# A change to a kernel

A Trainium2 kernel in Tile. Each change is traced through the code before it is run; then its result is given, and at the end why.

## The inputs

From the reference program:

~~~python
D_MODEL = 1024
BATCH = 1
SEQ = 1024
DEPTH = 1
EPS = 1e-6
CHUNK = 128
GM_GROUPS = 8
GM_GROUP_DIM = 64
GM_WIDTH = GM_GROUPS * GM_GROUP_DIM
WINDOW = 128
Q_HEADS = 8
KV_HEADS = 2
Q_PER_KV = Q_HEADS // KV_HEADS
HEAD_DIM = 64
ATTN_WIDTH = Q_HEADS * HEAD_DIM
KV_WIDTH = KV_HEADS * HEAD_DIM
REL_BUCKETS = 32
REL_MAX_EXACT = REL_BUCKETS // 2
REL_MAX_DIST = 128
N_GROUPS_MOE = 4
EXPERTS_PER_GROUP = 4
N_EXPERTS = N_GROUPS_MOE * EXPERTS_PER_GROUP
TOP_K = 2
EXPERT_FF = 512
MASK_VALUE = -1e30
SPLIT_SIZES = (GM_WIDTH, GM_WIDTH, ATTN_WIDTH, KV_WIDTH, KV_WIDTH, D_MODEL, D_MODEL)
SPLIT_POINTS = tuple(int(v) for v in np.cumsum(SPLIT_SIZES)[:-1])
IN_WIDTH = int(sum(SPLIT_SIZES))
kernel_name = "hybrid_gmlp_swa_sink_hiermoe_block"
_drawn_inputs = setup_inputs
def setup_inputs(seed: int = 0) -> dict:
    key = jax.random.key(seed)
    ks = jax.random.split(key, 20)
    f32 = jnp.float32
    nrm = lambda k, shape, scale: jax.random.normal(k, shape, f32) * scale
    L = DEPTH
    return {
        "x": jax.random.normal(ks[0], (BATCH, SEQ, D_MODEL), f32),
        "attn_norm_g": 1.0 + nrm(ks[1], (L, D_MODEL), 0.02),
        "w_in": nrm(ks[2], (L, D_MODEL, IN_WIDTH), D_MODEL ** -0.5),
        "gm_v_norm_g": 1.0 + nrm(ks[3], (L, GM_WIDTH), 0.02),
        "gm_w_spatial": nrm(ks[4], (L, GM_GROUPS, CHUNK, CHUNK), CHUNK ** -0.5),
        "gm_b_spatial": 1.0 + nrm(ks[5], (L, GM_GROUPS, CHUNK), 0.02),
        "attn_sinks": nrm(ks[6], (L, Q_HEADS), 0.5),
        "rel_bias": nrm(ks[7], (REL_BUCKETS, Q_HEADS), 0.5),
        "w_proj_a": nrm(ks[8], (L, GM_WIDTH, D_MODEL), GM_WIDTH ** -0.5),
        "w_proj_b": nrm(ks[9], (L, ATTN_WIDTH, D_MODEL), ATTN_WIDTH ** -0.5),
        "w_out": nrm(ks[10], (L, D_MODEL, D_MODEL), D_MODEL ** -0.5),
        "ffn_norm_g": 1.0 + nrm(ks[11], (L, D_MODEL), 0.02),
        "router_group_w": nrm(ks[12], (L, D_MODEL, N_GROUPS_MOE), D_MODEL ** -0.5),
        "router_group_b": nrm(ks[13], (L, N_GROUPS_MOE), 0.01),
        "router_expert_w": nrm(ks[14], (L, N_GROUPS_MOE, D_MODEL, EXPERTS_PER_GROUP), D_MODEL ** -0.5),
        "router_expert_b": nrm(ks[15], (L, N_GROUPS_MOE, EXPERTS_PER_GROUP), 0.01),
        "expert_w_gate": nrm(ks[16], (L, N_EXPERTS, D_MODEL, EXPERT_FF), D_MODEL ** -0.5),
        "expert_w_up": nrm(ks[17], (L, N_EXPERTS, D_MODEL, EXPERT_FF), D_MODEL ** -0.5),
        "expert_w_down": nrm(ks[18], (L, N_EXPERTS, EXPERT_FF, D_MODEL), EXPERT_FF ** -0.5),
        "final_norm_g": 1.0 + nrm(ks[19], (D_MODEL,), 0.02),
    }
def setup_inputs(seed=0):
    import zlib
    import numpy as np
    out = dict(_drawn_inputs(seed))
    spreads = {}
    factors = {'attn_norm_g': 2.819,
     'gm_v_norm_g': 25.859,
     'gm_b_spatial': 14.624,
     'attn_sinks': 49.842,
     'router_group_b': 42.664,
     'router_expert_b': 64.0,
     'final_norm_g': 8.038,
     'ffn_norm_g': 8.0}
    for name, (base, spread) in spreads.items():
        noise = np.random.default_rng([zlib.crc32(name.encode()), seed]).standard_normal(out[name].shape)
        drawn = base * np.exp(spread * noise) if base else spread * noise
        out[name] = __import__('jax').numpy.asarray(drawn.astype(out[name].dtype))
    for name, factor in factors.items():
        out[name] = (out[name] * factor).astype(out[name].dtype)
    return out
~~~

## The kernel

This version passes the check below. Parts that the changes do not touch are left out, as marked.

~~~python
import math
from contextlib import ExitStack
import concourse.bass as bass
import concourse.tile as tile
from concourse import mybir
from concourse._compat import with_exitstack
from concourse.masks import make_identity
F32 = mybir.dt.float32
F32R = mybir.dt.float32r
BF16 = mybir.dt.bfloat16
I32 = mybir.dt.int32
AF = mybir.ActivationFunctionType
# ... lines 13 to 16 left out
P = 128
H = P // 2
S = 1024
D = 1024
KT = D // P
NT = S // P
HT = 4
HS = HT * P
NH = 8
HD = 64
GM = 512
NG = 8
NE = 16
NGRP = 4
FF = 512
FK = FF // P
EPS = 1e-6
NEG = -1e30
CAP = S
XW = D + 8
NOWHERE = 1 << 20
C_U, C_V, C_Q, C_K, C_VV, C_GA, C_GB = 0, 512, 1024, 1536, 1664, 1792, 2816
# ... lines 39 to 52 stand in the diff
WARM = 32
WARM_ROUTE = 20
# ... lines 55 to 64 stand in the diff
    return bass.AP(tensor=ap.tensor, offset=ap.offset + offset, ap=dims)
@with_exitstack
def kernel_body(
    ctx: ExitStack,
    tc: tile.TileContext,
    x: bass.AP,
    attn_norm_g: bass.AP,
    w_in: bass.AP,
    gm_v_norm_g: bass.AP,
    gm_w_spatial: bass.AP,
    gm_b_spatial: bass.AP,
    attn_sinks: bass.AP,
    rel_bias: bass.AP,
    w_proj_a: bass.AP,
    w_proj_b: bass.AP,
    w_out: bass.AP,
    ffn_norm_g: bass.AP,
# ... lines 82 to 94 left out
):
# ... lines 96 to 107 left out
    h_d = dram.tile([S, D], F32, name="h_d")
    bias_1 = dram.tile([NH, 384], F32, name="bias_1")
    bias_d = dram.tile([NH, P, 384], F32, name="bias_d")
    const = ctx.enter_context(tc.tile_pool(name="const", bufs=1))
    small = ctx.enter_context(tc.tile_pool(name="small", bufs=2))
    rawp = ctx.enter_context(tc.tile_pool(name="rawp", bufs=3))
    ringp = ctx.enter_context(tc.tile_pool(name="ringp", bufs=5))
    t4 = ctx.enter_context(tc.tile_pool(name="t4", bufs=6))
    slots = ctx.enter_context(tc.tile_pool(name="slots", bufs=12))
    ps = ctx.enter_context(tc.tile_pool(name="ps", bufs=1, space=PSUM))
    def tmp4(shape, dt, name):
        t = t4.tile([P, XW], F32, tag="t4", name=name)
# ... lines 120 to 133 left out
        return slots.tile(shape, dt, tag="s8", name=name)
# ... lines 135 to 142 left out
    def split_hi_lo(hi, lo, src, scale=None):
        if scale is None:
            nc.scalar.activation(hi, src, AF.Copy)
            return nc.vector.tensor_tensor(lo, src, hi, ALU.subtract)
        nc.scalar.activation(hi, src, AF.Copy, scale=scale)
        return nc.vector.scalar_tensor_tensor(lo, src, scale, hi, ALU.mult, ALU.subtract)
    def raw_granule(name, srcs):
        raw = rawp.tile([P, 1024], F32, tag="raw", name=f"raw_{name}")
        for view, src in srcs:
            nc.sync.dma_start(view(raw), src)
        return raw
    def granule(name, srcs, lo=nc.vector, raw=None):
        if raw is None:
            raw = raw_granule(name, srcs)
        w = ringp.tile([P, 2, 1024], F32R, tag="w", name=f"w_{name}")
        nc.scalar.activation(w[:, 0, :], raw, AF.Copy)
        lo.tensor_tensor(w[:, 1, :], raw, w[:, 0, :], ALU.subtract)
        return w
    def mm3(acc, lhi, llo, rhi, rlo, start, stop):
        nc.tensor.matmul(acc, lhi, rhi, start=start, stop=False)
        nc.tensor.matmul(acc, lhi, rlo, start=False, stop=False)
        return nc.tensor.matmul(acc, llo, rhi, start=False, stop=stop)
    def keep_warm(bank, n):
        warm = bank("ps_warm")
        for _ in range(n):
# ... lines 168 to 185 left out
        for _ in rsqrt_steps(*args):
# ... lines 187 to 190 left out
            first_rows_of.append(
                nc.values_load(
                    base_i[0:1, p : p + 1], engines=[mybir.EngineType.SP],
                    min_val=0, max_val=(NE - 1) * CAP,
                )
            )
        return first_rows_of[p]
    class Granules:
        def __init__(self):
            self.raw = {}
            self.split_tiles = []
        def srcs(self, g):
            p, k = divmod(g, 12)
            if k < KT:
                rows = bass.ds(first_row(p) + k * P, P)
                return [(lambda r: r[:, 0:FF], wg[rows, :]), (lambda r: r[:, FF : 2 * FF], wu[rows, :])]
            return [(lambda r: r, wd[bass.ds(first_row(p) // 2 + (k - KT) * P, P), :])]
# ... lines 208 to 217 stand in the diff
            elif at == "early":
                raw = early[0][:, 1, :]
            else:
                bufs = 2 if at == "raw" else 1
                raw = moe.tile([P, XW], F32, tag=at, bufs=bufs, name=f"raw_e{g}")[:, 0:1024]
            for view, src in self.srcs(g):
                nc.sync.dma_start(view(raw), src)
# ... lines 225 to 255 stand in the diff
            self.load_others(g)
    granules = Granules()
    early = []
    region = ExitStack()
    def load_consts():
        nat = tmp4([(NGRP + 1) * KT, 640], F32, "nat")
        for g in range(NGRP):
            nc.gpsimd.dma_start(
                nat[g * KT : (g + 1) * KT, 0:512],
                router_expert_w[0, g].rearrange("(k p) e -> k (p e)", p=P),
            )
        nc.gpsimd.dma_start(
            nat[NGRP * KT :, 0:512], router_group_w[0].rearrange("(k p) g -> k (p g)", p=P)
        )
        nc.gpsimd.dma_start(nat[0:KT, 512:640], ffn_norm_g[0].rearrange("(k p) -> k p", p=P))
        nc.gpsimd.dma_start(nat[KT : KT + NG, 512:640], gm_b_spatial[0])
        nc.gpsimd.dma_start(sinks, attn_sinks[0].partition_broadcast(P))
# ... lines 273 to 278 left out
    def setup_consts(nat):
# ... lines 280 to 288 left out
        nc.vector.tensor_copy(g2T, turned[:, 0:KT])
        nc.vector.tensor_copy(bsT, turned[:, KT : KT + NG])
        by_e = pt[:, 0 : 4 * rows].rearrange("p (e x) -> p e x", x=rows)
        for g in range(NGRP + 1):
            at = (g + 1) % (NGRP + 1) * 4
            nc.vector.tensor_tensor(
                rw[:, :, at : at + 4],
                by_e[:, :, g * KT : (g + 1) * KT].rearrange("p e k -> p k e"),
                g2T[:, :, None].to_broadcast([P, KT, 4]), ALU.mult,
# ... lines 298 to 317 left out
    g2T = const.tile([P, KT], F32, name="g2T")
# ... lines 319 to 322 left out
    moe = None
    own = islot = cnt_i = dup_i = dup2_i = start_i = base_i = most_i = rank_at = None
    with ExitStack() as dctx:
# ... lines 326 to 350 left out
        def setup_ws(hf):
            wsT = slot8([P, 2, NG, P], F32R, f"wsT_{hf}")
            for hh in range(2):
# ... lines 354 to 365 left out
                split_hi_lo(
# ... lines 367 to 370 left out
        def load_gB(src, name):
            g = tmp4([P, D], F32, name)
            nc.scalar.dma_start(g, src.partition_broadcast(P))
            return g
        def proj_T(acc, w, xh):
            for k in range(KT):
                mm3(
# ... lines 378 to 383 left out
        def col_granule(name, c0, raw=None):
            return granule(name, col_srcs(c0), raw=raw)[:].rearrange("p s (k c) -> p s k c", c=P)
# ... lines 386 to 391 left out
        def q_granule(hf, i, raw):
            w = ringp.tile([P, 2, 1024], F32R, tag="w", name=f"w_q{i}_{hf}")
            for g in range(2):
                src = raw[:].rearrange("p (k g c d) -> p k g c d", k=2, g=2, d=HD)[:, :, g]
                parts = w[:].rearrange("p s (k c g d) -> p s k c g d", k=2, g=2, d=HD)[:, :, :, :, g]
                split_hi_lo(parts[:, 0], parts[:, 1], src)
# ... lines 398 to 408 left out
        def proj_rows(acc, lhi, llo, gs):
            for k in range(KT):
                g = gs[k // 2]
                mm3(acc, lhi(k), llo(k), g[:, 0, k % 2, :], g[:, 1, k % 2, :], k == 0, k == KT - 1)
        def normed_rows(hf):
# ... lines 414 to 418 left out
            def load(i):
                xts[i] = tmp4([P, D], F32, f"x_{n0 + i}")
                return nc.sync.dma_start(xts[i], x[(n0 + i) * P : (n0 + i + 1) * P, :])
            def rstd_steps(i):
                n = n0 + i
                xns[i] = tmp4([P, D], F32, f"xn_{n}")
# ... lines 425 to 427 left out
                yield nc.vector.tensor_scalar(ms, ssq, 1.0 / D, EPS, ALU.mult, ALU.add)
                rstds[i] = small.tile([P, 1], F32, tag="rstd", name=f"n1_{n}_rstd")
                yield from rsqrt_steps(rstds[i][:], ms[:], 1, f"n1_{n}")
            def scale(i, gB1):
                nc.vector.scalar_tensor_tensor(xns[i], xts[i], rstds[i], gB1, ALU.mult, ALU.mult)
            def transposed(i):
                for q in range(2):
# ... lines 435 to 440 left out
                    split_hi_lo(
                        xh[0][q][sl], xh[1][q][sl], pt[:].rearrange("p (k t) -> p k t", t=P)
                    )
            return xh, load, rstd_steps, scale, transposed
# ... lines 445 to 448 left out
        def gmlp_v(hf, xh, gmg):
            vln = [slot8([P, HT, GM], F32R, f"vln{i}_{hf}") for i in range(2)]
            accs, acts = {}, []
            def products(i, gs, j):
                t = slice(i * P, (i + 1) * P)
                if j == 0:
                    accs[i] = ps_mm(f"ps_gv_{hf}_{i}")
                for a, b in ((0, 0), (1, 0), (0, 1)):
                    for k in (2 * j, 2 * j + 1):
                        nc.tensor.matmul(
                            accs[i], xh[a][k // 4][:, k % 4, t], gs[j][:, b, k % 2, :],
                            start=k + a + b == 0, stop=k == KT - 1 and b == 1,
                        )
            def normed(i):
                gv = tmp2(f"gv_{hf}_{i}")
                acts.append(nc.scalar.activation(gv, accs[i], AF.Gelu_apprx_tanh))
# ... lines 465 to 472 left out
                nc.vector.scalar_tensor_tensor(gv, gv, mv[:, 0:1], gmg, ALU.subtract, ALU.mult)
                split_hi_lo(vln[0][:, i, :], vln[1][:, i, :], gv, scale=rs[:, 0:1])
# ... lines 475 to 478 left out
        def first_input():
# ... lines 480 to 484 left out
            ):
                keep_warm(ps_sc, WARM)
                xh, load, rstd_steps, scale, transposed = normed_rows(0)
# ... lines 488 to 493 left out
                scale(0, gB1)
# ... lines 495 to 502 left out
                scale(1, gB1)
# ... lines 504 to 511 left out
                scale(2, gB1)
# ... lines 513 to 516 left out
                for i in range(1, HT):
# ... lines 518 to 522 left out
                    if i == 1:
                        run(rstd_steps(3))
                        scale(3, gB1)
# ... lines 526 to 529 left out
        def second_input():
            xh, load, rstd_steps, scale, transposed = normed_rows(1)
            load(0)
            gB1 = load_gB(attn_norm_g[0], "gB1_1")
            for i in range(HT):
                run(rstd_steps(i))
                scale(i, gB1)
# ... lines 537 to 548 left out
        def half(hf, xh, vln, first):
# ... lines 550 to 553 left out
            if hf > 0:
                for t in (*k2, *klo):
                    nc.scalar.activation(t[:, 0:P], t[:, 4 * P : 5 * P], AF.Copy)
                nc.scalar.activation(vt[:, 0], vt[:, 4], AF.Copy)
            raws, nat, of_bias = first or ({}, None, None)
            w = col_granule(f"k_{hf}", C_K, raws.get("k"))
# ... lines 560 to 564 left out
            for g in range(2):
                gp = halves[g]
                nc.scalar.activation(k2[g][gp, P : 5 * P], acc[gp], AF.Copy)
                nc.vector.tensor_tensor(
                    klo[g][gp, P : 5 * P], acc[gp], k2[g][gp, P : 5 * P], ALU.subtract
                )
                nc.scalar.activation(k2[g][halves[1 - g], P : 5 * P], acc[gp], AF.Copy)
            w = col_granule(f"v_{hf}", C_VV, raws.get("v"))
# ... lines 573 to 575 left out
            nc.scalar.activation(vT, acc, AF.Copy)
            def values():
# ... lines 578 to 580 left out
                for g in range(2):
                    split_hi_lo(
# ... lines 583 to 585 left out
            accs = [ps_mm(f"ps_q{c}_{hf}") for c in range(4)]
            gs = [q_granule(hf, i, q_load(hf, i)) for i in range(4)]
            def queries(c, k):
                w, pc = gs[k // 2], slice(c * P, (c + 1) * P)
                return mm3(
                    accs[c], w[:, 0, k % 2, pc], w[:, 1, k % 2, pc],
# ... lines 592 to 598 left out
            for c in range(4):
                for k in (KT - 2, KT - 1):
                    last = queries(c, k)
                for g in range(2):
                    lo = split_hi_lo(
                        qS[g][halves[g], c, :], qS[g][halves[1 - g], c, :], accs[c][halves[g]],
                        scale=HD ** -0.5,
# ... lines 606 to 613 left out
            for g2 in range(NG // 2):
                pp = ps_mm(f"ps_sv_{hf}_{g2}")
                for j in range(2):
                    g = 2 * g2 + j
                    dsl = slice(g * HD, (g + 1) * HD)
                    mm3(
# ... lines 620 to 631 left out
            for i in range(HT):
# ... lines 633 to 637 left out
                gu = tmp2(f"gu_{hf}_{i}")
                nc.scalar.activation(gu, acc, AF.Gelu_apprx_tanh)
                nc.vector.tensor_tensor(sv[:, i, :], sv[:, i, :], gu, ALU.mult)
# ... lines 641 to 644 left out
                split_hi_lo(aT[0][sl], aT[1][sl], pt[:].rearrange("p (k t) -> p k t", t=P))
            mg = [slot8([P, 4, HS], F32, f"mg{i}_{hf}") for i in range(2)]
            bT = [slot8([P, 4, HS], F32R, f"bT{i}_{hf}") for i in range(2)]
            def attn_probs(i, g):
# ... lines 649 to 656 left out
                for j in range(2):
# ... lines 658 to 662 left out
                    for c2 in range(2):
                        c = 2 * j + c2
                        h = 4 * g + c
                        nc.vector.tensor_tensor_reduce(
                            out=sc[:, c, 0:kw], in0=pp[:, c2 * 256 : c2 * 256 + kw],
                            in1=bias[:, h, b0 : b0 + kw], scale=-1.0, scalar=nsinks[:, h : h + 1],
                            op0=ALU.add, op1=ALU.min, accum_out=nm[:, c : c + 1],
                        )
                        nc.scalar.activation(
                            sc[:, c, 0:kw], sc[:, c, 0:kw], AF.Exp, bias=nm[:, c : c + 1], scale=-1.0,
# ... lines 673 to 685 left out
            def attn_values(i, g, sc):
# ... lines 687 to 690 left out
                for kb in range(nk):
# ... lines 692 to 697 left out
                    split_hi_lo(pT[:, 0, :], pT[:, 1, :], pt)
                    vb = i + kb + (2 - nk)
                    for part in range(2):
                        nc.tensor.matmul(
                            pv, vt[:, vb, g, :], pT[:, part, :],
                            start=kb + part == 0, stop=kb == nk - 1 and part == 1,
# ... lines 704 to 706 left out
                nc.scalar.activation(b, pv[other], AF.Copy)
                nc.vector.tensor_tensor(b, pv[gp], b, ALU.add)
                split_hi_lo(bT[0][gp, :, tiles[i]], bT[1][gp, :, tiles[i]], b)
            def gate(br, j, c_gate):
# ... lines 711 to 714 left out
                return th, nc.scalar.activation(th, acc, AF.Tanh, scale=0.5)
            def proj(br, j, wp, srcT):
                acc = ps_mm(f"ps_p{br}{j}_{hf}")
                pc = slice((j % 2) * P, (j % 2 + 1) * P)
                for k in range(4):
                    mm3(
# ... lines 721 to 724 left out
            def wp_granule(br, j):
                cs = slice(j * P, (j + 2) * P)
                if br == "a":
                    srcs = [(lambda r: r[:].rearrange("p (k c) -> p k c", c=2 * P),
                             w_proj_a[:, cs].rearrange("(k p) c -> p k c", p=P))]
                else:
                    srcs = [
                        (lambda r, g=g: r[g * HD : (g + 1) * HD, :].rearrange("p (k c) -> p k c", c=2 * P),
                         w_proj_b[g * 256 : (g + 1) * 256, cs].rearrange("(k p) c -> p k c", p=HD))
# ... lines 734 to 753 left out
            for j in range(KT):
# ... lines 755 to 763 left out
                for i in range(HT):
                    split_hi_lo(ms[i][:, 0, j, :], ms[i][:, 1, j, :], dst[:, tiles[i]], scale=0.5)
            if hf == 1:
                nonlocal moe
                dctx.close()
                moe = ctx.enter_context(tc.tile_pool(name="moe", bufs=2))
                t2_pool.append(moe)
                setup_moe()
            hs = [slot8([P, 2, D], F32, f"h{i}_{hf}") for i in range(2)]
# ... lines 773 to 777 left out
            for nh in range(2):
                gs = row_granules(f"wo{nh}_{hf}_", w_out, nh * 512)
                if hf == 1 and nh == 0:
                    early.append(slot8([P, 2, D], F32, "early"))
                    for g in range(9):
                        granules.load(g)
                for i in range(HT):
# ... lines 785 to 791 left out
                    if hf == 1:
                        for g in SPLIT_AT[nh][i]:
                            granules.split(g)
# ... lines 795 to 801 left out
                    if last and i == HT - 1:
                        granules.high(7)
# ... lines 804 to 838 left out
        def logits(n, nh, h, ssq):
            junk = tmp2(f"junk_{n}_{nh}")
            nc.scalar.activation(junk, h, AF.Square, accum_out=ssq)
# ... lines 842 to 844 left out
            hT = tmp2(f"hT_{n}_{nh}")
            nc.scalar.activation(hT, pt, AF.Copy)
            pl = ps_sc(f"ps_l_{n}_{nh}")
            for k in range(4):
                nc.tensor.matmul(
                    pl[:, 0:20], hT[:, k * P : (k + 1) * P], rw[:, 4 * nh + k, :],
# ... lines 851 to 875 left out
        def place(i, hl, oh):
            if i == 0:
                xlate.extend(ps_mm(f"ps_late_{nh}") for nh in range(2))
            for nh in range(2):
                cs = slice(nh * 512, (nh + 1) * 512)
                for j in range(2):
                    nc.tensor.matmul(
                        xlate[nh], oh, hl[:, j, cs], start=(i + j == 0), stop=(i + j == len(LATE))
                    )
        def route(n, hs, ssq, lg, lg_first, pl):
            T = len(hs)
            if n == LATE[0]:
                xearly.append(early[0][:, 0, :])
                nc.gpsimd.dma_start(xearly[0], xs_d[0:P, 0:D])
# ... lines 890 to 893 left out
            yield nc.vector.tensor_scalar(ms, ms, 1.0 / D, EPS, ALU.mult, ALU.add)
# ... lines 895 to 901 left out
            for i, h in enumerate(hs):
                row, r = tmp4([P, XW], F32, f"row_{n + i}"), rstd[:, i : i + 1]
                rows.append(row)
                if n + i in LATE:
                    hl = slot8([P, 2, D], F32R, f"hl_{n + i}")
                    nc.scalar.activation(hl[:, 0, :], h, AF.Copy, scale=r)
                nc.scalar.activation(row[:, 0:D], h, AF.Copy, scale=r)
                if n + i in LATE:
                    oh = moe.tile([P, 256], F32, tag="hid", name=f"place_{n}")[:, 0:P].bitcast(F32R)
                    late.append((hl, oh))
                    for nh in range(2):
                        cs = slice(nh * 512, (nh + 1) * 512)
                        nc.gpsimd.tensor_tensor(hl[:, 1, cs], row[:, cs], hl[:, 0, cs], ALU.subtract)
                nc.gpsimd.tensor_copy(row[:, D + 4 : D + 5].bitcast(I32), ids[:, n + i : n + i + 1])
                nc.gpsimd.memset(row[:, D + 5 : XW], 0.0)
# ... lines 917 to 971 left out
            def weights():
                yield nc.vector.tensor_tensor(
                    ge, gl, gm[:, :, None].to_broadcast([P, T, 4]), ALU.subtract
                )
                nc.scalar.activation(ge, ge, AF.Exp)
                expert_onehot(0, oh1)
                yield
                yield nc.vector.tensor_tensor(dv, v2, v1, ALU.subtract)
                yield nc.vector.tensor_tensor(dv, dv, gohw, ALU.mult)
                yield nc.vector.tensor_reduce(
                    e2, dv[:].rearrange("p (t g) -> p t g", g=4), AX.X, ALU.add
                )
                nc.scalar.activation(e2, e2, AF.Exp)
                yield nc.vector.tensor_reduce(gsum, ge, AX.X, ALU.add)
            yield from take_turns(ranks(), weights())
# ... lines 987 to 1008 left out
            def row_weights():
# ... lines 1010 to 1017 left out
                for i in range(T):
                    yield nc.vector.tensor_reduce(
                        rows[i][:, D : D + 4], cw[:, 0, i].rearrange("p (g e) -> p e g", e=4),
# ... lines 1021 to 1035 left out
        def clear_queues(j):
            if j == 0:
                zero = tmp4([P, XW], F32, "zero")
                nc.gpsimd.memset(zero, 0.0)
                nc.gpsimd.memset(zero[:, D + 4 : D + 5].bitcast(I32), NOWHERE)
# ... lines 1041 to 1057 left out
        for nh in range(2):
            cs = slice(nh * 512, (nh + 1) * 512)
            nc.vector.tensor_tensor(xearly[0][:, cs], xlate[nh], xearly[0][:, cs], ALU.add)
    def order_experts():
# ... lines 1062 to 1071 left out
        nc.vector.scalar_tensor_tensor(key, cnt, float(NE * CAP), ebase, ALU.mult, ALU.subtract)
# ... lines 1073 to 1078 left out
        at = square_tile("at")
        nc.vector.tensor_tensor(at, inner(rank), outer(rank_at), ALU.is_equal)
        base = moe.tile([P, NE], F32, tag="base", bufs=1, name="base")
        nc.vector.tensor_tensor(big, at, inner(ebase), ALU.mult)
# ... lines 1083 to 1085 left out
        nc.vector.tensor_tensor(big, at, inner(cnt), ALU.mult)
# ... lines 1087 to 1091 left out
        nc.vector.tensor_reduce(
            own[:, 2:NE], at[:, 2:NE].rearrange("p a (g e) -> p a e g", e=4), AX.X, ALU.add
# ... lines 1094 to 1096 left out
    def place_tables(ps, base):
# ... lines 1098 to 1107 left out
        nc.vector.tensor_tensor(dup, up, cn, ALU.subtract)
# ... lines 1109 to 1117 left out
    def transpose_x(xt, name, first=4, meta_src=None, xT=None):
        if xT is None:
            xT = slot8([P, 2, KT, P], F32R, f"xT_{name}")
        meta = moe.tile([P, 8], F32, tag="meta", bufs=4, name=f"meta_{name}")
        if meta_src is None:
            nc.gpsimd.tensor_copy(meta, xt[:, D:XW])
        else:
            nc.sync.dma_start(meta, meta_src)
        pts = []
        for q in range(2):
            pt = ps_tp(f"ps_xT_{name}_{q}")
            for k in range(4):
                nc.tensor.transpose(
                    pt[:, k * P : (k + 1) * P], xt[:, (4 * q + k) * P : (4 * q + k + 1) * P], ident
                )
            pts.append(pt[:].rearrange("p (k t) -> p k t", t=P))
        pieces = [(0, first), (first, 4), (4, 8)] if first < 4 else [(0, 4), (4, 8)]
        for k0, k1 in pieces:
            split_hi_lo(
                xT[:, 0, k0:k1, :], xT[:, 1, k0:k1, :], pts[k0 // 4][:, k0 % 4 : k0 % 4 + k1 - k0, :]
            )
# ... lines 1139 to 1151 stand in the diff
    def expert_tile(
        xT, meta, e, dup, name, at=None, keep=False, bank=ps_mm, bank_T=ps_sc, accs=None, done=0
    ):
        at = at or (lambda step: None)
        dn = granules.split_tiles[12 * e + KT : 12 * e + 12]
        hT = moe.tile([P, 2, FK, P], F32R, tag="hT", bufs=1, name=f"hT_{name}")
        accs = accs or [bank(f"ps_gu_{name}_{f}") for f in range(2)]
        gate_up = gate_up_of(xT, e, accs)
        def hidden(f):
            hid = moe.tile([P, 256], F32, tag="hid", name=f"hid_{name}_{f}")
            nc.scalar.activation(hid, accs[f][:, 0:256], AF.Silu)
            nc.vector.tensor_tensor(hid, hid, accs[f][:, 256:512], ALU.mult)
            return hid
        def hidden_T(f, hid):
            pt = bank_T(f"ps_hT_{name}_{f}")
            for k in range(2):
                nc.tensor.transpose(pt[:, k * P : (k + 1) * P], hid[:, k * P : (k + 1) * P], ident)
            ks = slice(2 * f, 2 * f + 2)
            split_hi_lo(
                hT[:, 0, ks, :], hT[:, 1, ks, :], pt[:, 0 : 2 * P].rearrange("p (k t) -> p k t", t=P)
            )
        for k in range(4):
# ... lines 1174 to 1176 left out
            at(("k", k))
        for k in range(4, KT):
            gate_up(0, k)
            if k % 2:
                at(("f0", k))
        hid0 = hidden(0)
        gate_up(1, 4)
        gate_up(1, 5)
        at(("f1", 5))
        hidden_T(0, hid0)
        gate_up(1, 6)
        gate_up(1, 7)
        hid1 = hidden(1)
        cw, parts = moe.tile([P, 1], F32, tag="cw", name=f"cw_{name}"), small.tile([P, 4], F32, tag="es")
        nc.vector.tensor_tensor_reduce(
            out=parts, in0=meta[:, 0:4], in1=own[:, e, :], scale=1.0, scalar=0.0,
            op0=ALU.mult, op1=ALU.add, accum_out=cw,
        )
        at(("f1", 7))
        ys = [bank(f"ps_y_{name}_{nh}") for nh in range(2)]
        def down(k):
            order = [(nh, i) for nh in range(2) for i in range(3)]
            if k == 0:
                order.sort(key=lambda o: o[1] == 2)
# ... lines 1201 to 1207 stand in the diff
        hidden_T(1, hid1)
        at(("y", 0))
        down(1)
        at(("y", 1))
        down(2)
        at(("y", 2))
        down(3)
        idx = meta[:, 4:5].bitcast(I32)
        if keep:
            return ys, cw
        yt = moe.tile([P, XW], F32, tag="yt", bufs=1, name=f"yt_{name}")[:, 0:D]
        nc.scalar.activation(yt[:, 0:512], ys[0], AF.Copy, scale=cw)
        nc.scalar.activation(yt[:, 512:D], ys[1], AF.Copy, scale=cw)
        if dup is not None:
            idx_t = moe.tile([P, 1], I32, tag="idx", name=f"idx_{name}")
            nc.gpsimd.tensor_tensor(idx_t, idx, dup, ALU.add)
            idx = idx_t[:]
        nc.gpsimd.indirect_dma_start(
            out=h_d[:], out_offset=bass.IndirectOffsetOnAxis(ap=idx, axis=0),
            in_=yt, in_offset=None, bounds_check=S - 1, oob_is_err=False, compute_op=ALU.add,
        )
    def first_rows(e):
        return load_x(xs_d[bass.ds(first_row(e), P), :], f"{e}", xt_first)
    def last_rows(e):
        n = nc.values_load(cnt_i[0:1, e : e + 1], min_val=0, max_val=S)
        start = nc.values_load(
            start_i[0:1, e : e + 1], engines=[mybir.EngineType.SP],
            min_val=0, max_val=NE * CAP - P,
        )
        meta = moe.tile([P, 8], F32, tag="meta2", bufs=1, name=f"meta2_{e}")
        for part in (slice(0, H), slice(H, P)):
            nc.sync.dma_start(meta[part], xs_d[bass.ds(start + H, H), D:XW], cond=n > P)
        xt = xt_last
        nc.sync.dma_start(xt[H:P], xs_d[bass.ds(start + H, H), :], cond=n > P)
        both = n > (P if e == NE - 1 else P + H)
        nc.sync.dma_start(xt[0:H], xs_d[bass.ds(start, H), :], cond=both)
# ... lines 1244 to 1250 stand in the diff
        for k in range(KT):
            nc.tensor.transpose(pt[:, k * H : (k + 1) * H], xt[lo, k * P : (k + 1) * P], ident[lo, lo])
        xT = xT[:, 0]
        ptk = pt[:].rearrange("p (k t) -> p k t", t=H)
        for ks in (slice(0, 2), slice(2, KT)):
            split_hi_lo(xT[:, ks, hi], xT[:, ks, lo], ptk[:, ks, :])
        fill(0)
        cw = moe.tile([P, 1], F32, tag="cw", name=f"cw_{name}")
        parts = small.tile([P, 4], F32, tag="es", name=f"own_{name}")
        nc.vector.tensor_tensor_reduce(
            out=parts, in0=meta[:, 0:4], in1=own[:, e, :], scale=1.0, scalar=0.0,
            op0=ALU.mult, op1=ALU.add, accum_out=cw,
        )
        idx = moe.tile([P, 1], I32, tag="idx", name=f"idx_{name}")
        nc.gpsimd.tensor_tensor(idx, meta[:, 4:5].bitcast(I32), dup2_i[:, e : e + 1], ALU.add)
        hT = moe.tile([P, 2, FK, P], F32R, tag="hT", bufs=1, name=f"hT_{name}")[:, 0]
        accs = [ps_sc(f"ps_gu_{name}_{f}") for f in range(2)]
# ... lines 1268 to 1274 stand in the diff
            low = tmp2(f"low_{name}_{f}")[hi]
            nc.scalar.activation(low, accs[f][lo], AF.Copy)
            hid = moe.tile([P, 256], F32, tag="hid", name=f"hid_{name}_{f}")[hi]
            nc.vector.tensor_tensor(hid, accs[f][hi, 0:256], low[:, 0:256], ALU.add)
            nc.scalar.activation(hid, hid, AF.Silu)
            nc.vector.tensor_tensor(low[:, 256:512], accs[f][hi, 256:512], low[:, 256:512], ALU.add)
            nc.vector.tensor_tensor(hid, hid, low[:, 256:512], ALU.mult)
            return hid
        def hidden_T(f, hid):
            pt = ps_tp(f"ps_hT_{name}_{f}")[:, 0:P]
            for k in range(2):
                nc.tensor.transpose(
                    pt[:, k * H : (k + 1) * H], hid[:, k * P : (k + 1) * P], ident[hi, hi]
                )
            ks = slice(2 * f, 2 * f + 2)
            split_hi_lo(hT[:, ks, hi], hT[:, ks, lo], pt.rearrange("p (k t) -> p k t", t=H))
        def down(k):
# ... lines 1292 to 1298 stand in the diff
            gate_up(0, k)
        hid0 = hidden(0)
        for k in range(KT - 1):
            gate_up(1, k)
        hidden_T(0, hid0)
        gate_up(1, KT - 1)
        hid1 = hidden(1)
        fill(1)
        ys = [ps_sc(f"ps_y_{name}_{nh}") for nh in range(2)]
        down(0)
        hidden_T(1, hid1)
        for k in range(1, FK):
            down(k)
        yt = moe.tile([P, XW], F32, tag="yt", bufs=1, name=f"yt_{name}")[hi, 0:D]
        for nh in range(2):
            cs = slice(nh * 512, (nh + 1) * 512)
            low = tmp2(f"ylow_{name}_{nh}")[hi]
            nc.scalar.activation(low, ys[nh][lo], AF.Copy, scale=cw[lo])
            nc.vector.scalar_tensor_tensor(yt[:, cs], ys[nh][hi], cw[hi], low, ALU.mult, ALU.add)
# ... lines 1318 to 1322 left out
        tc.mark_branch_hint_location(label, hint=stays, engines=[mybir.EngineType.PE])
    def last_tile(e, n, xlast, mlast, fill):
        banks = {"bank": ps_sc, "bank_T": ps_tp}
        xT = xT_last
        def beside(step):
            if step == ("f1", 7):
                fill(1)
        with tc.If(n > P, label=f"more{e}") as more:
            with tc.If(n <= P + H) as few:
                half_tile(xlast, xT, mlast, e, f"{e}h", fill)
            with few.Else():
                xl, ml = transpose_x(xlast, f"{e}l", 4, None, xT)
                fill(0)
                expert_tile(xl, ml, e, dup_i[:, e : e + 1], f"{e}l", beside, **banks)
        with more.Else():
            fill(0)
# ... lines 1339 to 1363 stand in the diff
        for f in range(2):
            hid = moe.tile([P, 256], F32, tag="hid", name=f"hid_{name}_{f}")
            nc.scalar.activation(hid, accs[f][:, 0:256], AF.Silu)
            nc.vector.tensor_tensor(hid, hid, accs[f][:, 256:512], ALU.mult)
            pt = ps_tp(f"ps_hT_{name}_{f}")
            for k in range(2):
                nc.tensor.transpose(pt[:, k * P : (k + 1) * P], hid[:, k * P : (k + 1) * P], ident)
            ks = slice(2 * f, 2 * f + 2)
            split_hi_lo(
                hT[:, 0, ks, :], hT[:, 1, ks, :], pt[:, 0 : 2 * P].rearrange("p (k t) -> p k t", t=P)
            )
        cw = moe.tile([P, 1], F32, tag="cw", name=f"cw_{name}")
        parts = small.tile([P, 4], F32, tag="es", name=f"own_{name}")
        nc.vector.tensor_tensor_reduce(
            out=parts, in0=meta[:, 0:4], in1=own_p, scale=1.0, scalar=0.0,
            op0=ALU.mult, op1=ALU.add, accum_out=cw,
        )
        ys = [ps_sc(f"ps_y_{name}_{nh}") for nh in range(2)]
        for k in range(FK):
# ... lines 1383 to 1389 stand in the diff
        nc.gpsimd.indirect_dma_start(
            out=h_d[:], out_offset=bass.IndirectOffsetOnAxis(ap=meta[:, 4:5].bitcast(I32), axis=0),
            in_=yt, in_offset=None, bounds_check=S - 1, oob_is_err=False, compute_op=ALU.add,
        )
    def middle_tiles():
        tables = dram.tile([2, NE], I32, name="tables")
        nc.sync.dma_start(tables[0:1, :], cnt_i[0:1, :])
        nc.sync.dma_start(tables[1:2, :], base_i[0:1, :])
        with tc.For_i(0, NE, 1) as p:
            p = nc.s_assert_within(p, 0, NE - 1, skip_runtime_bounds_check_because="0 <= p < NE")
            now = moe.tile([P, 8], F32, tag="meta", bufs=4, name="now")
            now_i = now[0:1, 0:2].bitcast(I32)
            nc.sync.dma_start(now_i, tables[:, bass.ds(p, 1)].rearrange("a b -> b a"))
            nc.sync.dma_start(now[:, 4:8], own[:, bass.ds(p, 1), :])
            n = nc.values_load(now_i[0:1, 0:1], min_val=0, max_val=S)
            with tc.If(n > 2 * P):
# ... lines 1406 to 1418 left out
    xt_first, xt_last = (tmp4([P, XW], F32, f"xt_{n}") for n in ("first", "last"))
    xT_last = slot8([P, 2, KT, P], F32R, "xT_last")
    xT, meta = transpose_x(xearly[0], "0", 2, xs_d[0:P, D:XW])
    granules.low(7)
    granules.load_others(7)
# ... lines 1424 to 1427 left out
    for g in range(9, 15):
        granules.split(g)
    nc.scalar.activation(one, one, AF.Silu)
    ordering = order_experts()
    for e in range(NE - 1):
        accs = [ps_mm(f"ps_gu_{e}_{f}") for f in range(2)]
        gate_up = gate_up_of(xT, e, accs)
        first = range(12 * e + 12, 12 * e + 12 + (FIRST if e else 0))
        def fill(k):
            gate_up(0, k)
            gate_up(1, k)
            if k == 0:
                for g in first:
                    granules.split(g)
        last_tile(e, n, *lasts, fill)
        got = {}
        def ahead(step):
# ... lines 1445 to 1448 left out
            if step == ("f1", 5):
                if e + 2 < NE:
                    hint(f"more{e + 1}", got["n"][0] > P)
                else:
                    got["most"] = nc.values_load(most_i[0:1, 0:1], min_val=0, max_val=S)
                    hint("many", got["most"] > 2 * P)
            if step == ("y", 1):
                got["x"] = transpose_x(xnext, f"{e + 1}", xT=xT)
            for part in (AHEAD_0, AHEAD_1, AHEAD)[min(e, 2)].get(step, "").split():
                g = 12 * (e + 1) + int(part[1:])
                if part[0] == "h":
                    granules.high(g)
                else:
                    granules.low(g)
                    granules.load_others(g)
            if step == ("y", 2) and e + 2 < NE:
                got["next"] = first_rows(e + 2)
        expert_tile(xT, meta, e, None, f"{e}", ahead, accs=accs, done=2)
        n, *lasts = got["n"]
        xT, meta = got["x"]
        xnext = got.get("next")
# ... lines 1470 to 1476 stand in the diff
        idx = meta[:, 4:5].bitcast(I32)
        if dup is not None:
            idx_t = moe.tile([P, 1], I32, tag="idx", name=f"idx_{name}")
            nc.gpsimd.tensor_tensor(idx_t, idx, dup, ALU.add)
            idx = idx_t[:]
        if tag == "s8":
            hr = slot8([P, 2, D], F32, f"hr_{name}")[:, 0, :]
        else:
            hr = moe.tile([P, D], F32, tag=tag, name=f"hr_{name}")[:]
        nc.gpsimd.memset(hr, 0.0)
        nc.gpsimd.indirect_dma_start(
            out=hr, out_offset=None, in_=h_d[:],
            in_offset=bass.IndirectOffsetOnAxis(ap=idx, axis=0),
            bounds_check=S - 1, oob_is_err=False,
        )
        return hr, idx
    def square(x, ssq):
        n = x.shape[-1]
        nc.scalar.activation(junk[:, 0:n], x, AF.Square, scale=D ** -0.5, accum_out=ssq)
# ... lines 1496 to 1500 left out
    def add_rows(ys, cw, rows, name, ghi=None):
        ssq = small.tile([P, 2], F32, tag="nm", name=f"ssqf_{name}")
        for nh in range(2):
            cs = slice(nh * 512, (nh + 1) * 512)
            nc.vector.scalar_tensor_tensor(rows[:, cs], ys[nh], cw, rows[:, cs], ALU.mult, ALU.add)
            square(rows[:, cs], ssq[:, nh : nh + 1])
        if ghi is not None:
            nc.vector.tensor_tensor(ghi, rows[:, 512:D], fgB[:, 512:D], ALU.mult)
# ... lines 1509 to 1514 left out
        )
        for before in puts:
            tc.declare_no_dep(p.ins, before.ins, reason="an expert has a token once")
        puts.append(p)
    def finish(ys, cw, rows, idx, name, also=()):
        ghi = tmp2(f"ghi_{name}")
        ssq = add_rows(ys, cw, rows, name, ghi)
        for other in also:
            put(*other)
        ms = small.tile([P, 1], F32, tag="ms", name=f"msf_{name}")
        nc.vector.scalar_tensor_tensor(ms, ssq[:, 0:1], EPS, ssq[:, 1:2], ALU.add, ALU.add)
        rstd = small.tile([P, 1], F32, tag="rstdf", name=f"rstdf_{name}")
        rsqrt(rstd[:], ms[:], 1, f"n3_{name}")
        nc.scalar.activation(rows[:, 512:D], ghi, AF.Copy, scale=rstd)
        final_scale(rows[:, 0:512], rstd, fgB[:, 0:512])
        put(rows, idx)
# ... lines 1531 to 1537 stand in the diff
    def squares(m):
        square(hb[m], ssqs[m // 4][:, m % 4 : m % 4 + 1])
    def times_g(m):
        nc.vector.tensor_tensor(hb[m], hb[m], fgB, ALU.mult)
    def all_rows(ys, cw, rows, name):
        rstd = [small.tile([P, 5 - g], F32, tag="rstdf", name=f"rstdf_{name}{g}") for g in range(2)]
        steps = [rstd_steps(rstd[g], ssqs[g][:], 5 - g, f"{name}{g}") for g in range(2)]
        def scale(m):
            r = rstd[m // 4][:, m % 4 : m % 4 + 1]
            if m in EARLY_G:
                nc.scalar.activation(hb[m], hb[m], AF.Copy, scale=r)
            else:
                final_scale(hb[m], r, fgB)
            nc.sync.dma_start(out[m * P : (m + 1) * P, :], hb[m])
        squares(4)
        ssq = add_rows(ys, cw, rows, name)
        nc.vector.tensor_tensor(ssqs[0][:, 4:5], ssq[:, 0:1], ssq[:, 1:2], ALU.add)
# ... lines 1555 to 1557 left out
        for _ in steps[0]:
# ... lines 1559 to 1561 left out
        for m in range(4):
            scale(m)
# ... lines 1564 to 1569 left out
        for _ in range(6):
            next(steps[1])
        yield
        for _ in steps[1]:
            pass
        yield
        scale(4)
        scale(6)
        yield
        scale(5)
        scale(7)
        yield
    def early_squares(step):
# ... lines 1583 to 1585 left out
        elif step == ("y", 2):
# ... lines 1587 to 1591 left out
    ys, cw = expert_tile(xT, meta, e, None, f"{e}", early_squares, keep=True)
    with tc.If(n > P):
        xl, ml = transpose_x(lasts[0], f"{e}l", 1, xT=xT_last)
        pieces = all_rows(ys, cw, rows, f"{e}a")
# ... lines 1596 to 1602 left out
    with tc.If(n <= P):
        for _ in all_rows(ys, cw, rows, f"{e}b"):
# ... lines 1605 to 1650 left out
~~~

## The check

Each version is built for the chip and then run in the instruction-level simulator with its race detector on. The run must end, and the outputs must be finite and agree with the reference within bounds. A version can fail by a data race, a semaphore race, a deadlock, NaN or inf, wrong values, a read of memory that it has not written, or a refusal by the build. The simulator fills memory that was never written with NaN and refuses most reads of bytes that still belong to an earlier tile. Tile gives a tile its slot at its first write; tiles of one tag take their slots in the order in which the code first writes them, while other ready work may be reordered; a deadlock over slots is found when the kernel is built. The race detector takes semaphore waits and drains, with what follows from them, as order. Queue order serves between TensorE's matmuls and transposes, except in the row-tile case below; on another engine it does not order a compute instruction's write after an earlier compute instruction's read, whatever the distance. It also counts as data races, when nothing orders them, two engines on one PSUM bank and 32-partition quadrant, reads included; two matmuls from different row tiles of one tiling mode into one bank and quadrant; and two Pool instructions in which different Q7 cores both read or both write the same 16 partitions, the cores being counted from each operand's start partition. A wait on an engine's compute instruction covers its earlier compute instructions. Most reads of SBUF or PSUM bytes last written under another tensor's name are refused, padding included.

## Change 1, to the kernel above

~~~diff
--- before.py
+++ after.py
@@ -39,14 +39,14 @@
 RSQRT_C2 = (2.0 ** (-26 / 27), 2.0 ** (-8 / 9), 2.0 ** (-2 / 3))
 LATE = (6, 7)
 SPLIT_AT = ((0,), (1,), (2,), (3,)), ((4, 5), (6,), (8,), ())
-FIRST = 3
+FIRST = 4
 AHEAD = {
-    ("k", 1): "h3 l3", ("k", 2): "h4 l4", ("k", 3): "h5 l5", ("f0", 5): "h6 l6",
-    ("f1", 5): "h7 l7 h8", ("f1", 7): "l8 h9", ("y", 0): "l9 h10", ("y", 1): "l10 h11", ("y", 2): "l11",
+    ("k", 1): "h4 l4", ("k", 2): "h5 l5", ("k", 3): "h6 l6", ("f0", 5): "h7 l7",
+    ("f1", 5): "h8 l8 h9", ("f1", 7): "l9 h10", ("y", 0): "l10 h11", ("y", 1): "l11",
 }
 AHEAD_0 = {("f1", 7): "h3 l3 h4 l4", ("y", 0): "h5 l5 h6 l6 h7 l7", ("y", 1): "h8 l8 h9 l9 h10 l10 h11 l11"}
 AHEAD_1 = {
-    ("f1", 5): "h3 l3 h4 l4 h5 l5", ("f1", 7): "h6 l6", ("y", 0): "h7 l7 h8 l8 h9 l9", ("y", 1): "h10 l10 h11 l11",
+    ("f1", 5): "h4 l4 h5 l5", ("f1", 7): "h6 l6", ("y", 0): "h7 l7 h8 l8 h9 l9", ("y", 1): "h10 l10 h11 l11",
 }
 ORDER_AT = {("f1", 5), ("y", 2)}
 RANK_AT = [0, 1, 8, 9, 7, 10, 6, 11, 5, 12, 4, 13, 3, 14, 15, 2]
@@ -55,10 +55,10 @@
 BESIDE = {("k", 1), ("k", 2), ("k", 3), ("f0", 5), ("f1", 5), ("f1", 7), ("y", 0), ("y", 1)}
 EARLY_G = (0, 1, 4, 5)
 RAW_FIRST = ("t4",) * 4 + ("raw", "raw", "yt", "hT", "early") + ("t4",) * 4 + ("yt", "early")
-RAW_NEXT = ("raw",) * 2 + ("t4",) * 4 + ("rawp",) * 3
+RAW_NEXT = ("t4", "rawp", "raw", "raw", "t4", "t4", "t4")
 LOAD_AFTER = {
-    **{g: (g + 9,) for g in range(4)}, 4: (15, 16), 5: (17, 18, 19), 6: (13,), 7: (), 8: (14,),
-    **{g: (g + 11,) for g in range(9, 13)}, 13: (), 14: (),
+    **{g: (g + 9,) for g in range(4)}, 4: (15, 16), 5: (17,), 6: (13,), 7: (), 8: (14,),
+    **{g: (g + 9,) for g in range(9, 13)}, 13: (), 14: (),
 }
 RSQRT_SEED = float(0x5F3759DF) - 2.0**31 - 13 / 27 * 2.0**23
 def dram_ap(ap, offset, dims):
@@ -208,10 +208,11 @@
         def load(self, g):
             if g >= 12 * NE:
                 return
-            at = RAW_FIRST[g] if g < len(RAW_FIRST) else RAW_NEXT[g % 9]
-            if g >= len(RAW_FIRST) + 9:
-                raw = self.raw[g - 9]
+            at = RAW_FIRST[g] if g < len(RAW_FIRST) else RAW_NEXT[g % 7]
+            if g >= len(RAW_FIRST) + 7:
+                raw = self.raw[g - 7]
             elif at == "rawp":
+                self.pair = [rawp.tile([P, 1024], F32R, tag="raw", name=f"w_e{g}_{i}") for i in range(2)]
                 raw = rawp.tile([P, 1024], F32, tag="raw", name=f"raw_e{g}")[:]
             elif at == "t4":
                 raw = tmp4([P, 1024], F32, f"raw_e{g}")
@@ -225,31 +226,35 @@
             self.raw[g] = raw
         def take(self, g):
             assert g == len(self.split_tiles)
-            if g >= 15:
-                w = self.split_tiles[g - 15]
+            if g >= 16:
+                w = self.split_tiles[g - 16 + (g == 12 * NE - 1)]
+            elif g == 15:
+                w = [t[:] for t in self.pair]
             elif g in (5, 7, 9, 11, 13):
                 w = ringp.tile([P, 2, 1024], F32R, tag="w", name=f"w_e{g}")
             else:
                 w = slot8([P, 2, 1024], F32R, f"w_e{g}")
+            if g < 15:
+                w = [w[:, i, :] for i in range(2)]
             self.split_tiles.append(w)
         def high(self, g):
             while len(self.split_tiles) <= g:
                 self.take(len(self.split_tiles))
             scale = {"scale": g2T[:, g % 12 : g % 12 + 1]} if g % 12 < KT else {}
-            nc.scalar.activation(self.split_tiles[g][:, 0, :], self.raw[g], AF.Copy, **scale)
+            nc.scalar.activation(self.split_tiles[g][0], self.raw[g], AF.Copy, **scale)
         def low(self, g):
             w, raw, k = self.split_tiles[g], self.raw[g], g % 12
             if k < KT:
                 nc.vector.scalar_tensor_tensor(
-                    w[:, 1, :], raw, g2T[:, k : k + 1], w[:, 0, :], ALU.mult, ALU.subtract
+                    w[1], raw, g2T[:, k : k + 1], w[0], ALU.mult, ALU.subtract
                 )
             else:
-                nc.vector.tensor_tensor(w[:, 1, :], raw, w[:, 0, :], ALU.subtract)
+                nc.vector.tensor_tensor(w[1], raw, w[0], ALU.subtract)
         def fill(self, g):
             self.high(g)
             self.low(g)
         def load_others(self, g):
-            for more in LOAD_AFTER.get(g, (g + 9,)):
+            for more in LOAD_AFTER.get(g, (g + 7,)):
                 self.load(more)
         def split(self, g):
             self.fill(g)
@@ -1139,13 +1144,13 @@
         return xT, meta
     def gate_up_of(xT, e, accs):
         gu = [
-            g[:].rearrange("p s (m f) -> p s m f", f=FF)
-            for g in granules.split_tiles[12 * e : 12 * e + KT]
+            [part.rearrange("p (m f) -> p m f", f=FF) for part in w]
+            for w in granules.split_tiles[12 * e : 12 * e + KT]
         ]
         def gate_up(f, k):
             fs = slice(f * 256, (f + 1) * 256)
             mm3(
-                accs[f], xT[:, 0, k, :], xT[:, 1, k, :], gu[k][:, 0, :, fs], gu[k][:, 1, :, fs],
+                accs[f], xT[:, 0, k, :], xT[:, 1, k, :], gu[k][0][:, :, fs], gu[k][1][:, :, fs],
                 k == 0, k == KT - 1,
             )
         return gate_up
@@ -1201,7 +1206,7 @@
             for nh, i in order:
                 a, b = ((0, 0), (0, 1), (1, 0))[i]
                 nc.tensor.matmul(
-                    ys[nh], hT[:, a, k, :], dn[k][:, b, nh * 512 : (nh + 1) * 512],
+                    ys[nh], hT[:, a, k, :], dn[k][b][:, nh * 512 : (nh + 1) * 512],
                     start=k + i == 0, stop=k == FK - 1 and i == 2,
                 )
         down(0)
@@ -1244,7 +1249,7 @@
         return n, xt, meta
     def half_tile(xt, xT, meta, e, name, fill):
         w = granules.split_tiles[12 * e : 12 * e + 12]
-        gu = [g[:].rearrange("p s (m f) -> p s m f", f=FF) for g in w[:KT]]
+        gu = [[part.rearrange("p (m f) -> p m f", f=FF) for part in g] for g in w[:KT]]
         dn = w[KT:]
         hi, lo = slice(0, H), slice(H, P)
         pt = ps_tp(f"ps_xT_{name}")
@@ -1268,7 +1273,7 @@
         def gate_up(f, k):
             for b in range(2):
                 nc.tensor.matmul(
-                    accs[f], xT[:, k, :], gu[k][:, b, :, f * 256 : (f + 1) * 256],
+                    accs[f], xT[:, k, :], gu[k][b][:, :, f * 256 : (f + 1) * 256],
                     start=k + b == 0, stop=k == KT - 1 and b == 1,
                 )
         def hidden(f):
@@ -1292,7 +1297,7 @@
             for nh in range(2):
                 for b in range(2):
                     nc.tensor.matmul(
-                        ys[nh], hT[:, k, :], dn[k][:, b, nh * 512 : (nh + 1) * 512],
+                        ys[nh], hT[:, k, :], dn[k][b][:, nh * 512 : (nh + 1) * 512],
                         start=k + b == 0, stop=k == FK - 1 and b == 1,
                     )
         for k in range(KT):
@@ -1339,25 +1344,25 @@
             fill(1)
     def middle_tile(own_p, base, start):
         name = "mid"
-        xm = granules.raw[18]
+        xm = granules.raw[15]
         nc.sync.dma_start(xm, xs_d[bass.ds(start, P), 0:D])
         xT, meta = transpose_x(xm, name, meta_src=xs_d[bass.ds(start, P), D:XW], xT=xT_last)
         def weights(k):
-            raw, w = granules.raw[19 + k % 5], granules.split_tiles[12 + k % 3]
+            raw, w = granules.raw[16 + k % 5], granules.split_tiles[1 + k % 3]
             if k < KT:
                 nc.sync.dma_start(raw[:, 0:FF], wg[bass.ds(base + k * P, P), :])
                 nc.sync.dma_start(raw[:, FF : 2 * FF], wu[bass.ds(base + k * P, P), :])
             else:
                 nc.sync.dma_start(raw, wd[bass.ds(base // 2 + (k - KT) * P, P), :])
-            split_hi_lo(w[:, 0, :], w[:, 1, :], raw, g2T[:, k : k + 1] if k < KT else None)
+            split_hi_lo(*w, raw, g2T[:, k : k + 1] if k < KT else None)
             return w
         accs = [ps_sc(f"ps_gu_{name}_{f}") for f in range(2)]
         for k in range(KT):
-            w = weights(k)[:].rearrange("p s (m f) -> p s m f", f=FF)
+            w = [part.rearrange("p (m f) -> p m f", f=FF) for part in weights(k)]
             for f in range(2):
                 fs = slice(f * 256, (f + 1) * 256)
                 mm3(
-                    accs[f], xT[:, 0, k, :], xT[:, 1, k, :], w[:, 0, :, fs], w[:, 1, :, fs],
+                    accs[f], xT[:, 0, k, :], xT[:, 1, k, :], w[0][:, :, fs], w[1][:, :, fs],
                     k == 0, k == KT - 1,
                 )
         hT = moe.tile([P, 2, FK, P], F32R, tag="hT", bufs=1, name=f"hT_{name}")
@@ -1383,7 +1388,7 @@
             w = weights(KT + k)
             for nh in range(2):
                 cs = slice(nh * 512, (nh + 1) * 512)
-                mm3(ys[nh], hT[:, 0, k, :], hT[:, 1, k, :], w[:, 0, cs], w[:, 1, cs], k == 0, k == FK - 1)
+                mm3(ys[nh], hT[:, 0, k, :], hT[:, 1, k, :], w[0][:, cs], w[1][:, cs], k == 0, k == FK - 1)
         yt = moe.tile([P, XW], F32, tag="yt", bufs=1, name=f"yt_{name}")[:, 0:D]
         for nh in range(2):
             nc.scalar.activation(yt[:, nh * 512 : (nh + 1) * 512], ys[nh], AF.Copy, scale=cw)
@@ -1470,7 +1475,7 @@
     with tc.If(got["most"] > 2 * P, label="many"):
         middle_tiles()
     e = NE - 1
-    junk = granules.split_tiles[12][:, 0, :]
+    junk = granules.split_tiles[1][0]
     fgB = moe.tile([P, XW], F32, tag="yt", bufs=1, name="fgB")[:, 0:D]
     nc.sync.dma_start(fgB, final_norm_g.partition_broadcast(P))
     def token_rows(meta, dup, name, tag="raw"):
@@ -1531,7 +1536,12 @@
     rows, idx = token_rows(meta, None, f"{e}")
     hb = []
     for m in range(NT):
-        h = xt_first[:, 0:D] if m == 6 else granules.raw[12 * NE - 9 + (8 if m == 7 else m)]
+        if m < 5:
+            h = granules.raw[(15, 18, 19, 20, 21)[m]]
+        elif m == 6:
+            h = xt_first[:, 0:D]
+        else:
+            h = rawp.tile([P, 1024], F32, tag="raw", name=f"hb_{m}")[:]
         nc.sync.dma_start(h, h_d[m * P : (m + 1) * P, :])
         hb.append(h)
     ssqs = [small.tile([P, 5 - g], F32, tag="ssq4", name=f"ssqf_{g}") for g in range(2)]
~~~

### Trace

1. Hunks in order.
   - Constants: `FIRST` 3 to 4; `AHEAD` and `AHEAD_1` shift by one granule.
   - `RAW_NEXT` shrinks from 9 to 7 entries. `LOAD_AFTER` gives 5: (17,), 9..12: g+9, default g+7.
   - `load`: ring of 7, and a `pair` of F32R tiles in pool `rawp`, tag "raw".
   - `take`/`high`/`low`: 16 split buffers instead of 15, each now a list of two APs; granule 191 is a special case.
   - `gate_up_of`, `down`, `half_tile`, `middle_tile`: indexing by list. `middle_tile` moves to raw[15], raw[16..20] and split tiles 1..3.
   - `junk`: split tile 1, high part.
   - `hb`: five raws by explicit index, `xt_first`, and two new `rawp` tiles.

2. Raw tags. Granules 15..21 take `RAW_NEXT[g % 7]`: 15%7=1 "rawp"; 16 and 17 "raw"; 18, 19, 20 at indices 4, 5, 6 "t4"; 21 at index 0 "t4". The threshold `g >= len(RAW_FIRST) + 7` is 22, so granule 22 reuses raw[15]. No index is skipped. Counts: t4 holds four raws plus `xt_first` and `xt_last`, which is 6 of 6 bufs; moe "raw" holds 2 of 2; `rawp` holds raw_e15 plus the pair, 3 of 3. No pool grows.

3. Is every granule loaded, once its slot is free? 0..8 come from `for g in range(9)`. Then 0..3 load 9..12; 4 loads 15, 16; 5 loads 17; 6 loads 13; 8 loads 14; 9..12 load 18..21; 15 loads 22, and so on. Every index to 191 appears.
   - Granule 16 takes the moe "raw" slot of granule 4, whose split is emitted just before `load_others(4)`. Granule 17 takes that of 5 in the same way.
   - 18..21 follow the splits of 9..12, whose raws are t4 tiles.
   - 15 takes a `rawp` slot left by the `raw_granule` tiles.
   
   No load waits for a split that is emitted later.

4. When does the pair get slots? The `rawp.tile` calls stand before raw_e15's, but the slot comes at first write. raw_e15 is written by DMA at load 15; the pair is written by `high(15)` and `low(15)`, at ("f1", 7) of expert 0 ("h3 l3"). The earlier projection raws in this pool are split before that. Three tiles in three slots cannot block.

5. Split-tile reuse. `w = self.split_tiles[g - 16 + ...]` maps g to tile g mod 16. At expert e, `first` covers 12e+12..12e+15, which sit on 12e-4..12e-1, the down weights of expert e-1. `last_tile(e)` runs before `expert_tile(e)`, and expert e-1 is then complete in program order. A fifth granule would hit 12e+0; four do not. This closes for e=1 (24..27 on tiles 8..11) and e=14 (180..183 on 164..167).

6. Do the `AHEAD` writes come after the last read of their tile?
   - "h4 l4" at ("k", 1) overwrites expert e's k=0, whose two `gate_up` calls are in `fill(0)`.
   - h5 at ("k", 2) overwrites k=1, in `fill(1)`. h6 at ("k", 3) overwrites k=2; h7 at ("f0", 5) overwrites k=3, with the k loop over.
   - h8 and h9 at ("f1", 5) follow `gate_up(1, 4)` and `gate_up(1, 5)`.
   - h10 at ("f1", 7) follows `gate_up(1, 6)`. h11 at ("y", 0) follows `gate_up(1, 7)`.
   
   The k-loop body is left out; `done=2` together with the two fills fits it. `AHEAD_1` starts at h4 after ("f1", 5), so 28 and 29 overwrite k=0 and 1, already read. In `AHEAD_0`, 15 goes to the pair and 16..23 to tiles 0..7, all after the gate/up loop. Granules 12..14 were split by `range(9, 15)`. Each table with `FIRST` covers 0..11 exactly once.

7. Granule 191: 191-16+1 = 176, tile 0, the down weights k=0 of expert 14. `high(191)` is at ("y", 0), and `down(0)` is emitted before that call. `low(191)` is at ("y", 1). Expert 15 then holds 180..190 on tiles 4..14 and 191 on tile 0; no two coincide. Tile 15, the pair, has its last reader in granule 175, expert 14's k=7.

8. `fill` is traced in three `tc.If` branches. Does a second trace corrupt Python state? `take` runs only while the list is short, and `load` re-sets `raw[g] = raw[g - 7]` to the same AP. For e=1 the loads are 31..34, all above 21, so no new tile is made in a branch.
   
   Could `first_row` do its `values_load` inside only one branch? The loads are 12e+19..12e+22, so p=e+1. That p was first needed at expert e-1, by l5: 12(e-1)+17+7 = 12(e+1), outside any If. The register is known beforehand.

9. First dynamic row: load 24 (p=2) now follows l5 at ("y", 0) of expert 0, where the default g+9 put it after granule 15 at ("f1", 7). It moves later, so whatever writes `base_i` has already been emitted if it was emitted for the earlier place.

10. Raw values: `low(g)` precedes `load_others(g)`, and h(g+7) follows it in the tables. For instance h9 needs l2, in `first`; h11 needs l4. For e=14, l4 is 184 and loads 191; l5 asks for 192 and returns. Each raw is written whole by one or two DMAs before it is read.

11. Operands. `[w[:, i, :] for i in range(2)]` gives [128, 1024] APs, and `part.rearrange("p (m f) -> p m f", f=FF)` gives [128, 2, 512], of which `[:, :, fs]` is the former operand. The pair is F32R like the other splits; ScalarE and VectorE write SBUF and TensorE reads it. `split_hi_lo(*w, raw, ...)` passes hi, lo, src, scale in order. A left-out line that indexed a split tile the old way cannot be judged.

12. `middle_tile`: `xm` is raw[15], and `raw[16 + k % 5]` stays in 16..20, so `xm` is never overwritten. Tiles 1..3 are expert 14's k=1..3 down weights (177..179), dead by then. Expert 15's weights (0, 4..14) survive the loop. All of 185..191 are split before, by ("y", 1) of expert 14, so the raws hold nothing pending.

13. `junk`, tile 1 part 0, is written as a discarded Square output; no live weight sits there. Tiles 2 and 3, both `slot8` tiles (only 5, 7, 9, 11, 13 are `ringp`), are free for any "s8" `token_rows`.

14. `hb`: m=0..4 use raws 15, 18..21; m=6 `xt_first`; m=5 and 7 new `rawp` tiles. raw_e15 stays live as hb[0], so exactly two slots are needed, those of the pair. Would 191 have kept one half alive? No: step 7 moved it to tile 0, so the pair's last access lies before. raw_e16 and raw_e17 are not in `hb`, which leaves both moe "raw" slots for `token_rows`. Each `hb` tile is filled by its own DMA over all 1024 columns before `squares` or `times_g`, under its own name.

15. Weighing. No PSUM bank, semaphore or engine assignment changes, and dependencies go through Tile's tracked tiles. The riskiest new access is hb_5 and hb_7 taking the pair's slots while expert 15 still has to compute; `w = self.split_tiles[g - 16 + (g == 12 * NE - 1)]` closes it by sending granule 191 to tile 0, after `down(0)` has read it. Nothing found leads to a failure; the forecast is a pass, with the left-out lines as the remaining doubt.

Verdict before the run: it passes the check (chance of passing: 88 in 100).

### Result

The version passed the check. It also gave the right result on a Trainium2 chip.

## Why change 1 passed

A near version deadlocked:

~~~text
DeadlockException: Deadlock detected!
Tile hr_15l_13721 (needed by I-13722, InstMemset from kernel.py::1491) is waiting for a slot of tag 'raw' of pool 'moe' (bufs=2); all of that tag's slots are held by hr_15_13570, raw_e16_5391.
If the tiles on a line above must be live at the same time, raise bufs= for their tag or give some of them another tag.
  line 1656, in kernel: with _tile.TileContext(nc) as tc:
~~~

From that version to this one:

~~~diff
--- before.py
+++ after.py
@@ -1538,5 +1538,5 @@
     for m in range(NT):
         if m < 5:
-            h = granules.raw[(16, 19, 20, 21, 22)[m]]
+            h = granules.raw[(15, 18, 19, 20, 21)[m]]
         elif m == 6:
             h = xt_first[:, 0:D]
~~~

The easiest place to break was the choice of raw buffers that become `hb`. In the code, `RAW_NEXT[g % 7]` puts granules 16 and 17 in pool `moe`, tag "raw" (bufs=2), 15 in `rawp`, and 18 to 21 in "t4". `token_rows` defaults to `tag="raw"`, and the last expert's row tiles are drawn from those same two slots. The line `h = granules.raw[(15, 18, 19, 20, 21)[m]]` names no granule in that tag, so both slots can be released and reused.

The near version's tuple was `(16, 19, 20, 21, 22)`; raw[22] is raw[15], so as a set of buffers it differs only in having 16 in place of 18; the rows that the others hold also change. Its message names the holders: `hr_15_13570` and `raw_e16_5391`, with `hr_15l_13721` waiting. As an `hb` row, raw_e16 stayed live past the memset of hr_15l, so no slot came free. Swapping 16 for 18 removes the holder.

The kernel before the change had the same rule covered: its raws 183 to 187 and 191, with 188 for m=5, avoid 189 and 190, the two with `g % 9` of 0 and 1, which sat in that tag.

The deciding rule, bufs slots against simultaneously live tiles of a tag, comes from the message.

The trace in hindsight. The forecast was right. Step 14 decided it: "raw_e16 and raw_e17 are not in `hb`, which leaves both moe "raw" slots for `token_rows`", exactly what the near version lacked.

Step 6 is false in one phrase: "Each table with `FIRST` covers 0..11 exactly once". `FIRST if e else 0` gives expert 0 none, and `AHEAD_0` covers only 3..11; 0..2 come from `range(9, 15)`.

Step 1 is false on one table: `AHEAD` shifts by one granule, but `AHEAD_1` only drops "h3 l3" and leaves its other entries in place.

Step 15 ranked the pair's slots as riskiest, though the near run broke at moe "raw". Steps 6 (the k loop), 9 (who writes `base_i`) and 11 (unseen indexing of split tiles) rested on left-out lines; the pass settles them for the simulator, and the chip run gave the right result.

To carry over. When a ring of buffers is shortened and its old tiles are reused late in the kernel, list the pool and tag behind each reused index, and count the tiles of that tag that later code must hold at the same time against its bufs.
